# Retention stage rescheduled head by head, with value projection groups, branch loads and slot counts rearranged around it

A Trainium2 kernel in Tile, reviewed for correctness before it was run.

## The reference

~~~python
import jax, jax.numpy as jnp
from jax import lax
import numpy as np
D_MODEL = 2048
BATCH = 1
SEQ = 512
DEPTH = 1
RET_HEADS = 8
RET_QK_DIM = 128
RET_V_DIM = 128
RET_QK_WIDTH = RET_HEADS * RET_QK_DIM
RET_WIDTH = RET_HEADS * RET_V_DIM
CONV_WIDTH = D_MODEL // 2
CONV_GROUPS = 8
CONV_K = 3
CHUNK = 128
N_BRANCH = 2
ROPE_BASE = 10000.0
EPS = 1e-6
COL_SIZES = (RET_QK_WIDTH, RET_QK_WIDTH, RET_WIDTH, RET_WIDTH,
             CONV_WIDTH, CONV_WIDTH, CONV_WIDTH, CONV_WIDTH,
             N_BRANCH * D_MODEL)
COL_SPLITS = tuple(int(c) for c in np.cumsum(COL_SIZES)[:-1])
IN_COLS = int(sum(COL_SIZES))
BRANCH_WIDTH = RET_WIDTH
kernel_name = "hybrid_retention_shortconv_gated_block"
def rmsnorm(x, gain):
    xf = x.astype(jnp.float32)
    y = xf * lax.rsqrt(jnp.mean(xf * xf, axis=-1, keepdims=True) + EPS)
    return (y * gain.astype(jnp.float32)).astype(x.dtype)
def rotary(x):
    s, dh = x.shape[1], x.shape[-1]
    pos = jnp.arange(s, dtype=jnp.float32)
    inv_freq = ROPE_BASE ** (-jnp.arange(0, dh, 2, dtype=jnp.float32) / dh)
    ang = pos[:, None] * inv_freq[None, :]
    cos = jnp.cos(ang)[None, :, None, :]
    sin = jnp.sin(ang)[None, :, None, :]
    xf = x.astype(jnp.float32)
    x1, x2 = jnp.split(xf, 2, axis=-1)
    return jnp.concatenate([x1 * cos - x2 * sin, x2 * cos + x1 * sin], axis=-1)
def retention_dir(q, k, v, log_gamma, strict):
    b, h, s, dk = q.shape
    dv = v.shape[-1]
    n = s // CHUNK
    qc = q.reshape(b, h, n, CHUNK, dk)
    kc = k.reshape(b, h, n, CHUNK, dk)
    vc = v.reshape(b, h, n, CHUNK, dv)
    pos = jnp.arange(CHUNK, dtype=jnp.float32)
    diff = pos[:, None] - pos[None, :]
    mask = (diff > 0) if strict else (diff >= 0)
    lg = log_gamma[:, None, None]
    decay = jnp.where(mask[None], jnp.exp(jnp.where(mask, diff, 0.0)[None] * lg), 0.0)
    scores = jnp.einsum('bhncd,bhnld->bhncl', qc, kc) * decay[None, :, None]
    intra = jnp.einsum('bhncl,bhnle->bhnce', scores, vc)
    k_w = jnp.exp((CHUNK - pos)[None, :] * log_gamma[:, None])
    kv = jnp.einsum('bhncd,hc,bhnce->bhnde', kc, k_w, vc)
    chunk_decay = jnp.exp(CHUNK * log_gamma)[None, :, None, None]
    def step(state, kv_n):
        return chunk_decay * state + kv_n, state
    _, states = lax.scan(step, jnp.zeros((b, h, dk, dv), jnp.float32), jnp.moveaxis(kv, 2, 0))
    states = jnp.moveaxis(states, 0, 2)
    q_w = jnp.exp(pos[None, :] * log_gamma[:, None])
    cross = jnp.einsum('bhncd,hc,bhnde->bhnce', qc, q_w, states)
    return (intra + cross).reshape(b, h, s, dv)
def bidirectional_retention(q, k, v, logit_fwd, logit_bwd):
    lg_f = jax.nn.log_sigmoid(logit_fwd.astype(jnp.float32))
    lg_b = jax.nn.log_sigmoid(logit_bwd.astype(jnp.float32))
    fwd = retention_dir(q, k, v, lg_f, strict=False)
    flip = lambda t: jnp.flip(t, axis=2)
    bwd = flip(retention_dir(flip(q), flip(k), flip(v), lg_b, strict=True))
    return fwd + bwd
def short_conv_centred(u, w):
    rhs = w[:, None, :].astype(u.dtype)
    return lax.conv_general_dilated(
        u, rhs, window_strides=(1,), padding=[(CONV_K // 2, CONV_K // 2)],
        dimension_numbers=('NWC', 'WIO', 'NWC'), feature_group_count=u.shape[-1])
def setup_inputs(seed: int = 0) -> dict:
    key = jax.random.key(seed)
    ks = jax.random.split(key, 12)
    f32 = jnp.float32
    x = jax.random.normal(ks[0], (BATCH, SEQ, D_MODEL), f32)
    norm_gain = 1.0 + 0.02 * jax.random.normal(ks[1], (DEPTH, D_MODEL), f32)
    w_in = jax.random.normal(ks[2], (DEPTH, D_MODEL, IN_COLS), f32) * D_MODEL ** -0.5
    base_logit = jnp.log(2.0 ** (5.0 + jnp.arange(RET_HEADS, dtype=f32)) - 1.0)
    decay_logit_fwd = base_logit[None] + 0.1 * jax.random.normal(ks[3], (DEPTH, RET_HEADS), f32)
    decay_logit_bwd = base_logit[None] + 0.1 * jax.random.normal(ks[4], (DEPTH, RET_HEADS), f32)
    ret_gn_gain = 1.0 + 0.02 * jax.random.normal(ks[5], (DEPTH, RET_WIDTH), f32)
    conv_w = jax.random.normal(ks[6], (DEPTH, CONV_K, CONV_WIDTH), f32) * CONV_K ** -0.5
    w_branch = jax.random.normal(ks[7], (DEPTH, N_BRANCH, BRANCH_WIDTH, D_MODEL), f32) * BRANCH_WIDTH ** -0.5
    w_out = jax.random.normal(ks[8], (DEPTH, D_MODEL, D_MODEL), f32) * D_MODEL ** -0.5
    final_gain = 1.0 + 0.02 * jax.random.normal(ks[9], (D_MODEL,), f32)
    return {"x": x, "norm_gain": norm_gain, "w_in": w_in,
            "decay_logit_fwd": decay_logit_fwd, "decay_logit_bwd": decay_logit_bwd,
            "ret_gn_gain": ret_gn_gain, "conv_w": conv_w, "w_branch": w_branch,
            "w_out": w_out, "final_gain": final_gain}
def reference(x, norm_gain, w_in, decay_logit_fwd, decay_logit_bwd, ret_gn_gain,
              conv_w, w_branch, w_out, final_gain):
    b, s, _ = x.shape
    for layer in range(DEPTH):
        h = rmsnorm(x, norm_gain[layer])
        proj = jnp.einsum('bsd,df->bsf', h, w_in[layer])
        q, k, v, g_ret, c_b, c_c, c_x, g_conv, merge_logits = jnp.split(proj, COL_SPLITS, axis=-1)
        q = rotary(q.reshape(b, s, RET_HEADS, RET_QK_DIM))
        k = rotary(k.reshape(b, s, RET_HEADS, RET_QK_DIM)) * (RET_QK_DIM ** -0.5)
        v = v.reshape(b, s, RET_HEADS, RET_V_DIM).astype(jnp.float32)
        to_bhsd = lambda t: jnp.transpose(t, (0, 2, 1, 3))
        o = bidirectional_retention(to_bhsd(q), to_bhsd(k), to_bhsd(v),
                                    decay_logit_fwd[layer], decay_logit_bwd[layer])
        o = jnp.transpose(o, (0, 2, 1, 3))
        o = o * lax.rsqrt(jnp.mean(o * o, axis=-1, keepdims=True) + EPS)
        o = o.reshape(b, s, RET_WIDTH) * ret_gn_gain[layer].astype(jnp.float32)
        branch_ret = (o * jax.nn.silu(g_ret.astype(jnp.float32))).astype(x.dtype)
        conv = short_conv_centred(c_c * c_x, conv_w[layer])
        branch_conv = c_b * conv * jax.nn.silu(g_conv)
        branches = jnp.stack([branch_ret, branch_conv], axis=2)
        up = jnp.einsum('bsnf,nfd->bsnd', branches, w_branch[layer])
        gates = jax.nn.sigmoid(merge_logits.reshape(b, s, N_BRANCH, D_MODEL))
        merged = jnp.sum(gates * up, axis=2)
        out = jnp.einsum('bsd,de->bse', merged, w_out[layer])
        x = x + out.astype(x.dtype)
    return rmsnorm(x, final_gain)
_drawn_inputs = setup_inputs
def setup_inputs(seed=0):
    import zlib
    import numpy as np
    out = dict(_drawn_inputs(seed))
    spreads = {}
    factors = {'norm_gain': 3.16, 'ret_gn_gain': 8.0, 'final_gain': 2.784}
    for name, (base, spread) in spreads.items():
        noise = np.random.default_rng([zlib.crc32(name.encode()), seed]).standard_normal(out[name].shape)
        drawn = base * np.exp(spread * noise) if base else spread * noise
        out[name] = __import__('jax').numpy.asarray(drawn.astype(out[name].dtype))
    for name, factor in factors.items():
        out[name] = (out[name] * factor).astype(out[name].dtype)
    return out
~~~

## The kernel before

This version passed the check below.

Parts that the change does not touch are left out, as marked.

~~~python
from contextlib import ExitStack
import numpy as np
import concourse.bass as bass
import concourse.tile as tile
from concourse import mybir
from concourse.masks import make_identity
from concourse._compat import with_exitstack
F32 = mybir.dt.float32
F32R = mybir.dt.float32r
I32 = mybir.dt.int32
AF = mybir.ActivationFunctionType
ALU = mybir.AluOpType
PSUM = bass.MemoryType.PSUM
P = 128
S = 512
D = 2048
H = 8
KT = D // P
NT = S // P
BW = 1024
EPS = 1e-6
TW = S + (NT - 1) * P
OFF = (NT - 1) * P
# ... lines 24 to 39 left out
):
# ... lines 41 to 43 left out
    const = ctx.enter_context(tc.tile_pool(name="const", bufs=1))
    big = ctx.enter_context(tc.tile_pool(name="big", bufs=1))
    tpp = ctx.enter_context(tc.tile_pool(name="tp", bufs=3, reuse_waits="tile"))
    WF = 7 * 256
    dr = ctx.enter_context(tc.tile_pool(name="dr", bufs=1, space=bass.MemoryType.DRAM))
    psx = ExitStack()
    pools = {"ps": psx.enter_context(tc.tile_pool(name="psA", bufs=2, space=PSUM))}
    def acc_tile():
        return pools["ps"].tile([P, 2, S], F32, name="acc", tag="acc")
    def T():
        return tpp.tile([P, 2, S], F32, name="T", tag="T")
    warm = const.tile([P, 1], F32, name="warm")
    nc.gpsimd.memset(warm, 0.0)
    nc.scalar.activation(warm, warm, AF.Copy)
    NG, GG, CW = KT, BW // P, 3 * BW // P
    NROW = GG + CW
    colp = const.tile([P, NG + NROW], F32, name="colp")
    lg = const.tile([P, 2, H], F32, name="lg")
    XC = D // S
    ssx = const.tile([P, NT, XC], F32, name="ssx")
    gate_d = dr.tile([2, KT, P, S], F32, name="gate_d")
    ret_d = dr.tile([GG, P, S], F32, name="ret_d")
    conv_d = dr.tile([GG, P, S], F32, name="conv_d")
    m1_d = dr.tile([KT, P, S], F32, name="m1_d")
    k_d = dr.tile([H, P, S], F32, name="k_d")
    q_d = dr.tile([H, P, S], F32, name="q_d")
    g_d = dr.tile([H, P, S], F32, name="g_d")
    v_d = dr.tile([H // 2, P, NT * 2 * P], F32, name="v_d")
    a21_d = dr.tile([2, KT // 2, P, 256], F32R, name="a21_d")
    hx = ExitStack()
    rsx = ExitStack()
    rsp = rsx.enter_context(tc.tile_pool(name="rsp", bufs=1, side="right", reuse_waits="tile"))
    rsrow = rsp.tile([P, S], F32, name="rsrow")
    rot = rsp.tile([P, 2, S], F32, name="rot")
    pools["wp"] = hx.enter_context(tc.tile_pool(name="wp", bufs=3, side="right", reuse_waits="tile"))
    RS = -8192.0
# ... lines 80 to 95 left out
    def load(pc, lo=0, hi=None):
        a, b = pc["dims"]
        if lo == 0:
            if pc.get("x4"):
                pc["F"] = fin["lr"].tile([P, WF], F32, name="raw", tag="raw4")
            else:
                pc["F"] = pools["wp"].tile([P, pools.get("WF", WF)], F32, name="raw", tag="raw", bufs=3)
            pc["raw"] = pc["F"][:, : a * b].rearrange("p (a b) -> p a b", a=a)
        pin(nc.sync.dma_start(out=pc["raw"][:, lo:hi], in_=pc["src"][:, lo:hi]))
    def split(pc, lo=0, hi=None):
        a, b = pc["dims"]
        if lo == 0:
            fl = []
            for n, k in (("whi", 3), ("wlo", 2)):
                if pc.get("last", 8) < 8 - k:
                    fl.append(fin[n][pc["last"]])
                else:
                    fl.append(pools["wp"].tile([P, pools.get("WF", WF)], F32R, name=n, tag=n, bufs=k))
            if pc.get("forms"):
                sums(pc)
                pc["w"] = fl
                split_to(fl[0], fl[1], pc["F"])
                return
            pc["w"] = [f[:, : a * b].rearrange("p (a b) -> p a b", a=a) for f in fl]
        split_to(pc["w"][0][:, lo:hi], pc["w"][1][:, lo:hi], pc["raw"][:, lo:hi])
    def sums(pc):
        f = pc["F"]
        low = f[:, 0:512].rearrange("p (r c x) -> p r c x", r=2, c=2)
        b12 = f[:, 512:1024].rearrange("p (r c x) -> p r c x", r=2, c=2)[:, :, 1, :]
        s = f[:, 1024:].rearrange("p (f r x) -> p f r x", f=3, r=2)
        b21, b22 = low[:, :, 0, :], low[:, :, 1, :]
        diag = bass.AP(b22.tensor, b22.offset, [b22.ap[0], [256, 2], [384, 2], [1, P]])
        both21 = b21.unsqueeze(2).broadcast_to([P, 2, 2, P])
        nc.vector.tensor_tensor(s[:, 0:2].rearrange("p f r x -> p r f x"), diag, both21, op=ALU.add)
        nc.vector.tensor_tensor(b21, s[:, 1], b22, op=ALU.add)
        nc.vector.tensor_tensor(s[:, 2], b21, b12, op=ALU.add)
    def split_to(hi, lo, src):
        pin(nc.scalar.activation(hi, src, AF.Copy))
        pin(nc.vector.tensor_tensor(lo, src, hi.bitcast(F32), op=ALU.subtract))
    def mm3(acc, l, r, start, stop, **kw):
        (lh, ll), (rh, rl) = l, r
        pin(nc.tensor.matmul(acc, lh, rh, start=start, stop=False, **kw))
        pin(nc.tensor.matmul(acc, lh, rl, start=False, stop=False, **kw))
        pin(nc.tensor.matmul(acc, ll, rh, start=False, stop=stop, **kw))
    background = []
    later = []
    def split_upto(n):
        while state["split"] < min(n, state["limit"]):
            split(pieces[state["split"]])
            state["split"] += 1
    def run(upto):
        while state["used"] < upto:
            i = state["used"]
            while state["loaded"] < min(i + 4, state["limit"]):
                load(pieces[state["loaded"]])
                state["loaded"] += 1
            split_upto(i + (3 if i >= XC - 1 else 1))
            pieces[i]["use"](pieces[i])
            state["used"] += 1
            for x in later:
                x[0] -= 1
            while later and later[0][0] < 0:
                later.pop(0)[1]()
            if background:
                for f in background.pop(0):
                    f()
    win = w_in[0].rearrange("(k p) c -> p k c", p=P)
    def group(src, nk, rhs, post, mid=None, ahead=None):
        st = {}
        for q in range(nk // 4):
            def use(pc, q=q):
                if q == 0:
                    st["acc"] = acc_tile()
                    if ahead:
                        ahead()
                wh, wl = pc["w"]
                first = bool(mid) and q == 0
                for n in range(8):
                        j, k = (n % 2, n // 2) if first else (n // 4, n % 4)
                        kt = 4 * q + k
                        c = slice(j * P, (j + 1) * P)
                        for t, r in rhs(kt):
                            mm3(
                                st["acc"][:, j, t : t + r.shape[2]],
                                (wh[:, k, c], wl[:, k, c]),
# ... lines 181 to 184 left out
                            )
                        if n == 1 and mid:
                            mid(q)
                if q == nk // 4 - 1:
                    post(st["acc"])
            pieces.append({"dims": (4, 256), "src": src[:, 4 * q : 4 * q + 4, :], "use": use})
    def group_s(src, post):
        st = {}
# ... lines 193 to 197 left out
        for q in range(KT // 4):
            def use(pc, q=q):
                if q == 0:
                    tiles = [fin["p4"].tile([P, 2, S], F32, name="acc", tag="acc") for _ in range(2)]
                    st["acc"] = tiles if state["banks"] else tiles[::-1]
                    state["banks"] += 1
                for n, (bank, half, b, a) in enumerate(order):
                    acc = st["acc"][bank // 2][:, bank % 2, half * 256 : half * 256 + 256]
                    for r in range(2):
                        x = token_form(a, q + 4 * r)
                        mm3(
                            acc,
                            [weight_form(w, b, r) for w in pc["w"]],
                            (x[:, 0], x[:, 1]),
                            q == 0 and r == 0 and n in seen,
                            q == KT // 4 - 1 and r == 1,
                            skip_group_check=True,
                        )
                if q == KT // 4 - 1:
                    post(combine(*st["acc"]))
            rows = src.rearrange("p (i q) c -> p i q c", q=4)[:, :, q, :]
            pieces.append({"dims": (4, 256), "src": rows, "use": use, "forms": True})
    def weight_form(w, name, r):
        at = {"v": 0, "b22": 128, "b11": 512, "b12": 640}
        if name in at:
            o = 256 * r + at[name]
        else:
            o = 1024 + 256 * "zuw".index(name) + 128 * r
        return w[:, o : o + 128]
    def token_form(name, j):
        if name in ("a11", "a12", "a22"):
            return h_part(j + 8 * (name[2] == "1"), 256 * (name[1] == "2"))
        i = ("d6", "d4", "a1", "a7").index(name)
        return part["forms"][j % 4][:, :, j // 4, i, :]
    def combine(x, y):
        t = T()
        flat = t.rearrange("p j (i s) -> p (j i) s", i=2)
        halves = lambda v: v.rearrange("p (i s) -> p i s", i=2)
        o = state["banks"] % 2 * 2 * S
        s, d = [halves(fin["sd"][:, o + i * S : o + i * S + S]) for i in range(2)]
# ... lines 238 to 244 left out
        nc.vector.tensor_tensor(flat[:, 0:4:3, :], d, halves(y[:, 1, :]), op=ALU.add)
        return t
    def token_forms(j):
        f4 = T().rearrange("p k (i s) -> p (k i) s", i=2)
        add = lambda o, x: nc.vector.tensor_tensor(o, x[:, 0].bitcast(F32), x[:, 1].bitcast(F32), op=ALU.add)
        for n, (kt, t) in enumerate(((8 + j, 0), (8 + j, 256))):
            add(f4[:, n], h_part(kt, t))
# ... lines 252 to 258 left out
        split_to(fm[:, 0, j // 4], fm[:, 1, j // 4], g)
    def group_tok(src, post):
        st = {}
        for q in range(KT // 4):
            def use(pc, q=q):
                if q == 0:
# ... lines 265 to 267 left out
                for t in range(NT):
                    for k in range(4):
# ... lines 270 to 272 left out
                        mm3(
                            av[:, t, :],
                            (x[:, 0, c], x[:, 1, c]),
                            (wh[:, k, :], wl[:, k, :]),
                            kt == 0 and t % 2 == 0,
                            kt == KT - 1,
                            skip_group_check=True,
                        )
                if q == KT // 4 - 1:
                    post(st["acc"])
            pieces.append({"dims": (4, 256), "src": src[:, 4 * q : 4 * q + 4, :], "use": use})
    h1 = big.tile([P, 2, KT // 2, S], F32R, name="h1", tag="h1")
    h00 = big.tile([P, 2, KT // 2, 256], F32R, name="h00", tag="h00")
    hold = {}
    def h_part(kt, t):
        j = kt % 8
        if kt < 8:
            return h1[:, :, j, t : t + 256]
        return hold["h10"](j) if t else h00[:, :, j, :]
    def h_rows(kt):
        if kt < 8:
            return [(0, h1[:, :, kt, :])]
        return [(0, h_part(kt, 0)), (256, h_part(kt, 256))]
    part = {}
    rps = {}
    def tmp(n="tmp"):
        return rps["sb"].tile([P, S], F32, name=n, tag="tmp", bufs=5)
    xst = ExitStack()
    xp = xst.enter_context(tc.tile_pool(name="xp", bufs=2, side="right", reuse_waits="tile"))
    rows = xp.tile([NROW, P], F32, name="rows", bufs=1)
    grow = xp.tile([NG, P], F32, name="grow", bufs=1)
    nc.scalar.dma_start(out=grow, in_=norm_gain[0].rearrange("(a p) -> a p", p=P))
    lraw = xp.tile([P, 2, H], F32, name="lraw", bufs=1)
    ident = xp.tile([P, P], F32, name="ident", bufs=1)
    make_identity(nc, ident)
    onesf = xp.tile([P, P], F32, name="onesf", bufs=1)
    nc.gpsimd.memset(onesf, 1.0 / P)
    xb = [xp.tile([P, 2, NT, S], F32, name=f"xb{i}", tag="xb") for i in range(2)]
    xc = [xb[c // 2][:, c % 2] for c in range(XC)]
    def load_x(c, lo=0, hi=S):
        for t in range(NT):
            pin(nc.sync.dma_start(out=xc[c][:, t, lo:hi], in_=xs[t][:, c * S + lo : c * S + hi]))
    def split_k(k):
        if k % 2:
            split(pieces[0], k - 1, k + 1)
    def transpose_x(c, then=None):
        for k in range(NT):
            kt = c * NT + k
            pt = xps.tile([P, S], F32, name="xtp")
# ... lines 322 to 334 left out
    def square_x(c):
        for t in range(NT):
            junk = xp.tile([P, S], F32, name="junk", tag="junk")
# ... lines 338 to 343 left out
    def rms_x():
        a = const.tile([P, NT], F32, name="msx")
        nc.vector.tensor_reduce(a, ssx, axis=mybir.AxisListType.X, op=ALU.add)
        nc.vector.tensor_scalar(a, a, 1.0 / D, EPS, op0=ALU.mult, op1=ALU.add)
        rs = const.tile([P, NT], F32, name="rsx")
# ... lines 349 to 352 left out
        sp = xps.tile([P, S], F32, name="xtp")
# ... lines 354 to 359 left out
        for i in range(2):
            nc.vector.tensor_tensor(rot[:, i, :], rot[:, i, :], rsrow, op=ALU.mult)
        return rs
    def log_decays():
        l16 = lraw.rearrange("p a h -> p (a h)")
# ... lines 365 to 384 left out
    def both(row):
        return row.unsqueeze(1).broadcast_to([P, 2, S])
    def pair(d, i):
        return d[2 * i : 2 * i + 2].rearrange("d p s -> p d s")
    def rotary_post(d, i):
        def post(acc):
            if "rs" not in rps:
                rps["rs"] = rms_x()
            sw = T()
            r = T() if acc.tensor.name.startswith("acc") else acc
            nc.scalar.activation(sw[0:64], acc[64:128], AF.Copy)
            nc.scalar.activation(sw[64:128], acc[0:64], AF.Copy)
# ... lines 397 to 399 left out
            nc.gpsimd.dma_start(out=pair(d, i), in_=r)
        return post
    def v_post(i):
        def post(acc):
            v = T().rearrange("p a b -> p (a b)")
            av = acc.rearrange("p b (u c) -> p (b u) c", u=2)
            for t in range(NT):
                nc.scalar.activation(v[:, t * 256 : t * 256 + 256], av[:, t, :], AF.Copy, scale=rps["rs"][:, t : t + 1])
            nc.gpsimd.dma_start(out=v_d[i], in_=v)
        return post
    def g_post(i):
        def post(t):
# ... lines 412 to 414 left out
            for j in range(2):
                c = colp[:, NG + 2 * i + j : NG + 2 * i + j + 1]
                nc.vector.scalar_tensor_tensor(sg[:, j], t[:, j], c, sg[:, j], op0=ALU.mult, op1=ALU.mult)
            nc.gpsimd.dma_start(out=pair(g_d, i), in_=sg)
        return post
    SCALE = float(np.float32(P) ** np.float32(-0.5))
    def decay_table(h):
        tb = rps["sb"].tile([P, TW], F32, name="tb", bufs=1)
        dist = rps["dist"]
        nc.vector.tensor_scalar(tb, dist, lg[:, 1, h : h + 1], None, op0=ALU.mult)
        nc.vector.scalar_tensor_tensor(tb, dist, lg[:, 0, h : h + 1], tb, op0=ALU.mult, op1=ALU.min)
        nc.scalar.activation(tb, tb, AF.Exp)
        heads[h]["tb"] = tb
    def score(h, m):
        hd = heads[h]
        (qh, ql), (kh, kl) = hd["q"], hd["k"]
        sp = rps["p"].tile([P, S], F32, name="sp", tag="sp")
        c = slice(m * P, (m + 1) * P)
        mm3(sp, (kh[:, c], kl[:, c]), (qh, ql), True, True)
        s = tmp()
        o0 = OFF - m * P
        nc.vector.scalar_tensor_tensor(s, sp, SCALE, hd["tb"][:, o0 : o0 + S], op0=ALU.mult, op1=ALU.mult)
        sh = rps["sb"].tile([P, S], F32R, name="sh", bufs=3)
        sl = rps["sb"].tile([P, S], F32R, name="sl", bufs=3)
        split_to(sh, sl, s)
        hd["s", m] = (sh, sl)
    def outp(h, m):
        hd = heads[h]
        if m == 0:
            hd["o"] = rps["p"].tile([P, S], F32, name="op", tag="op")
        vh, vl = hd["v"]
        mm3(hd["o"], (vh[:, m, h % 2, :], vl[:, m, h % 2, :]), hd["s", m], m == 0, m == NT - 1)
    def square(h):
        hd = heads[h]
        sq = tmp()
        nc.scalar.activation(sq, hd["o"], AF.Square)
        sh = rps["sb"].tile([P, S], F32R, name="sh", bufs=3)
        sl = rps["sb"].tile([P, S], F32R, name="sl", bufs=3)
        nc.vector.tensor_copy(sh, sq)
        nc.vector.tensor_tensor(sl, sq, sh.bitcast(F32), op=ALU.subtract)
        hd["sq"] = (sh, sl)
    def rms_o(h):
        hd = heads[h]
        sh, sl = hd["sq"]
        mp = rps["p"].tile([P, S], F32, name="sp", tag="sp")
        ones = rps["ones"]
        nc.tensor.matmul(mp, ones, sh, start=True, stop=False)
        nc.tensor.matmul(mp, ones, sl, start=False, stop=True)
        a = tmp()
        nc.vector.tensor_scalar(a, mp, EPS, None, op0=ALU.add)
        y = tmp()
        nc.scalar.activation(y, a, AF.Ln)
        nc.scalar.activation(y, y, AF.Exp, scale=-0.5)
        hd["a"], hd["y"] = a, y
    def finish(h):
        hd = heads[h]
        a, y = hd["a"], hd["y"]
        t = tmp()
        nc.vector.scalar_tensor_tensor(t, y, -0.5, y, op0=ALU.mult, op1=ALU.mult)
        nc.vector.tensor_tensor(t, t, a, op=ALU.mult)
# ... lines 475 to 477 left out
        if h < 4:
            nc.gpsimd.dma_start(out=ret_d[h], in_=y)
        else:
            split_to(rps["br0"][:, 0, h], rps["br0"][:, 1, h], y)
    def fetch(i):
        v = T()
        nc.gpsimd.dma_start(out=v.rearrange("p a b -> p (a b)"), in_=v_d[i])
        heads[2 * i, "v"] = v
    def split_v(i):
        sb = rps["sb"]
        v = heads[2 * i, "v"].rearrange("p a (t e) -> p (a t) e", t=4)
        hi = sb.tile([P, NT, 2, P], F32R, name="vh", bufs=1)
        lo = sb.tile([P, NT, 2, P], F32R, name="vl", bufs=1)
        split_to(hi.rearrange("p t j e -> p (t j) e"), lo.rearrange("p t j e -> p (t j) e"), v)
        for h in (2 * i, 2 * i + 1):
            heads.setdefault(h, {})["v"] = (hi, lo)
    def fetch_head(h):
        hd = heads.setdefault(h, {})
        for n, d in (("k", k_d), ("q", q_d)):
            hd[n + "f"] = rps["sb"].tile([P, S], F32, name="st", tag="st", bufs=2)
            nc.gpsimd.dma_start(out=hd[n + "f"], in_=d[h])
    def split_head(h):
        hd = heads[h]
        for n in ("k", "q"):
            hi = rps["sb"].tile([P, S], F32R, name=n + "h")
            lo = rps["sb"].tile([P, S], F32R, name=n + "l")
            split_to(hi, lo, hd[n + "f"])
            hd[n] = (hi, lo)
    def fetch_g(h):
        heads[h]["g"] = rps["sb"].tile([P, S], F32, name="g", tag="g", bufs=1)
        nc.gpsimd.dma_start(out=heads[h]["g"], in_=g_d[h])
    def open_branch():
        br0 = rps["br0"] = big.tile([P, 2, GG, S], F32R, name="br0", tag="h1")
        brs[0] = lambda kt: [(0, br0[:, :, kt, :])]
        for i in range(2):
            load_branch(0, i)
    def retention_program():
        L = lambda f, *v: (lambda: f(*v))
        steps = [[] for _ in range(6 * (H // 2) + 3)]
        for i in range(H // 2):
            a, b = 2 * i, 2 * i + 1
            own = [
                [L(split_v, i), L(split_head, a), L(decay_table, a), L(fetch_head, b)],
                [L(score, a, 0), L(score, a, 1)],
                [L(outp, a, 0), L(outp, a, 1), L(score, a, 2), L(score, a, 3), L(fetch_g, a)],
                [L(outp, a, 2), L(outp, a, 3), L(square, a), L(split_head, b), L(decay_table, b)],
                [L(score, b, 0), L(score, b, 1), L(rms_o, a)] + ([L(fetch, i + 1), L(fetch_head, a + 2)] if b + 1 < H else []),
                [L(outp, b, 0), L(outp, b, 1), L(score, b, 2), L(score, b, 3), L(finish, a), L(fetch_g, b)],
                [L(outp, b, 2), L(outp, b, 3), L(square, b)],
                [L(rms_o, b)],
                [L(finish, b)],
            ]
            for k, s in enumerate(own):
                steps[6 * i + k] += s
        steps[16].insert(0, open_branch)
        n = 21
        return [[]] + [sum(steps[k * len(steps) // n : (k + 1) * len(steps) // n], []) for k in range(n)]
    hTf = h_rows
    def cols(base, i):
        return win[:, :, base + 256 * i : base + 256 * i + 256]
    for i in range(4):
        kp = rotary_post(k_d, i)
        if i == 0:
            kl = lambda acc, kp=kp: background.extend([[], [lambda: kp(acc)]])
            group(cols(BW, i), KT, hTf, kl, mid_x)
        else:
            group(cols(BW, i), KT, hTf, kp)
    for i in range(2):
        group_tok(cols(2 * BW, i), v_post(i))
    n_a = len(pieces)
    wb = [w_branch[0, n].rearrange("(k p) c -> p k c", p=P) for n in range(2)]
    def gate_post(i):
        n, d = i // 8, i % 8
        def post(t):
            nc.vector.tensor_tensor(t, t, both(rsrow), op=ALU.mult)
            nc.scalar.activation(t, t, AF.Sigmoid)
            nc.gpsimd.dma_start(out=pair(gate_d[n], d), in_=t)
        return post
    cs = {}
    def conv_posts(i):
        def cc_post(t):
            cs["u"] = t
        def cx_post(t):
            u = cs["u"]
            nc.vector.tensor_tensor(u, u, t, op=ALU.mult)
            rs2 = T()[:, 0, :]
            nc.vector.tensor_tensor(rs2, rsrow, rsrow, op=ALU.mult)
            nc.vector.tensor_tensor(u, u, both(rs2), op=ALU.mult)
            y = cs["y"] = t
            for j in range(2):
                col = [colp[:, NG + GG + k * GG + 2 * i + j : NG + GG + k * GG + 2 * i + j + 1] for k in range(3)]
# ... lines 569 to 580 left out
        def cg_post(t):
# ... lines 582 to 586 left out
            nc.gpsimd.dma_start(out=conv_d[2 * i : 2 * i + 2].rearrange("d p s -> p d s"), in_=t)
        return ((1, cc_post), (2, cx_post), (0, cb_post), (3, cg_post))
    others = [(cols(0, i), rotary_post(q_d, i)) for i in range(4)] + [(cols(3 * BW, i), g_post(i)) for i in range(4)]
    others += [(cols(8 * BW, i), gate_post(i)) for i in list(range(8, 16)) + list(range(8))]
    for i in range(BW // 256):
        for n, (off, post) in enumerate(conv_posts(i)):
            group_s(cols((4 + off) * BW, i), post)
            for _ in range((1, 2, 1, 2)[n]):
                group_s(*others.pop(0))
    assert not others
    n_s = len(pieces)
    for i in range(n_a + 4, n_s, 4):
        pieces[i]["x4"] = True
    mT = []
    ms = {}
    def load_gate(i):
        g = T()
        nc.gpsimd.dma_start(out=g, in_=pair(gate_d[1], i))
        ms["g", i] = g
    def conv_up_post(i):
        def post(acc):
            t = ms["g", i]
            nc.vector.tensor_tensor(t, acc, t, op=ALU.mult)
            nc.gpsimd.dma_start(out=pair(m1_d, i), in_=t)
        return post
    def slot(n, i):
        return rps["stg"][:, n, i % 2]
    def load_merge(i):
        nc.gpsimd.dma_start(out=slot(0, i), in_=pair(gate_d[0], i))
        nc.gpsimd.dma_start(out=slot(1, i), in_=pair(m1_d, i))
    def ret_up_post(i):
        def post(acc):
            t = slot(0, i)
            nc.vector.tensor_tensor(t, acc, t, op=ALU.mult)
            nc.vector.tensor_tensor(t, t, slot(1, i), op=ALU.add)
            k = slice(2 * i, 2 * i + 2)
            split_to(mT[0][:, k, :], mT[1][:, k, :], t)
            if i + 2 < D // 256:
                load_merge(i + 2)
        return post
    def up_group(n, i, post):
        c = slice(i * 256, (i + 1) * 256)
        if n == 1:
            ahead = lambda: load_gate(i)
            group(wb[n][:, :, c], BW // P, lambda kt: brs[n](kt), post, ahead=ahead)
        else:
            group(wb[n][:, :, c], BW // P, lambda kt: brs[n](kt), post)
    for n in range(2):
        up_group(1, n, conv_up_post(n))
    for i in range(2, 4):
        group_tok(cols(2 * BW, i), v_post(i))
        up_group(1, i, conv_up_post(i))
    for i in range(4, 8):
        up_group(1, i, conv_up_post(i))
    n_r = len(pieces)
    for i in range(D // 256):
        up_group(0, i, ret_up_post(i))
    n_up = len(pieces)
    def load_branch(n, i):
        d = (ret_d, conv_d)[n]
        t = T()
        nc.gpsimd.dma_start(out=t, in_=pair(d, i))
        k = slice(2 * i, 2 * i + 2)
        hi, lo = (bt[i][:, 0], bt[i][:, 1]) if n else (rps["br0"][:, 0, k, :], rps["br0"][:, 1, k, :])
        split_to(hi, lo, t)
    wo = w_out[0].rearrange("(k p) c -> p k c", p=P)
    NE = D // S
    def out_tile(e, t, acc, c0=0, w=S):
        c = slice(e * S + c0, e * S + c0 + w)
        y = fin["y"][t]
        nc.vector.tensor_tensor(y[:, c], acc, y[:, c], op=ALU.add)
        i = e + (c0 > 0)
        junk = fin["pool"].tile([P, S], F32, name="junk", tag="junk", bufs=1)
        nc.scalar.activation(junk[:, :w], y[:, c], AF.Square, accum_out=fin["ss"][:, t, i : i + 1])
        a = fin["a"][:, t : t + 1]
        if c.stop < D:
            nc.vector.tensor_scalar(a, fin["ss"][:, t, i : i + 1], 1.0 / D, EPS if i == 0 else a, op0=ALU.mult, op1=ALU.add)
            nc.gpsimd.tensor_tensor(y[:, c], y[:, c], fin["g"][:, c], op=ALU.mult)
            return
        nc.vector.tensor_scalar(a, fin["ss"][:, t, i : i + 1], 1.0 / D, a, op0=ALU.mult, op1=ALU.add)
        rs = fin["rs"][:, t : t + 1]
        rsqrt_col(fin["pool"], a, rs, fin["t"][:, t : t + 1])
        def put(lo, hi):
            nc.sync.dma_start(out=outs[t][:, lo:hi], in_=y[:, lo:hi])
        k = [0, 384, 768, 1280, D]
        nc.scalar.activation(y[:, k[0] : k[1]], y[:, k[0] : k[1]], AF.Copy, scale=rs)
# ... lines 673 to 680 left out
    def out_group(e):
        st, cut = {}, []
        last = e == NE - 1
        for q in range(KT // 2):
            def use(pc, q=q):
                if q == 0 and not last:
                    pool = fin["ps2"] if e % 2 == 0 else pools["ps"]
                    st["acc"] = [pool.tile([P, 2, S], F32, name="acc", tag="acc") for _ in range(2)]
                st[q] = pc["w"]
                if not last:
                    for t in range(NT):
                        for k in range(2):
                            kt = 2 * q + k
                            c = slice(t * P, (t + 1) * P)
                            mm3(
# ... lines 696 to 698 left out
                                kt == 0,
                                kt == KT - 1,
                            )
                    if q == KT // 2 - 1:
                        for t in range(NT):
                            out_tile(e, t, st["acc"][t // 2][:, t % 2, :])
                elif q == KT // 2 - 1:
                    for t in range(NT):
                        c = slice(t * P, (t + 1) * P)
                        w = S if t < NT - 1 else S // 2
                        for b in range(S // w):
                            acc = acc_tile()
                            f = slice(b * w, (b + 1) * w)
                            for kt in range(KT):
                                wh, wl = st[kt // 2]
                                mm3(
# ... lines 715 to 717 left out
                                    kt == 0,
                                    kt == KT - 1,
                                )
                            out_tile(e, t, acc[:, 0, :w], b * w, w)
            pc = {"dims": (2, S), "src": wo[:, 2 * q : 2 * q + 2, e * S : (e + 1) * S], "use": use}
            if last:
                pc["last"] = q
            cut.append(pc)
        return cut
    NX = 5
    cuts = [out_group(e) for e in range(NE)]
    for e in range(NE - 1):
        for q, pc in enumerate(cuts[e]):
            pieces.append(pc)
            if e == NE - 2 and 1 <= q <= NX:
                pieces.append(cuts[-1][q - 1])
    pieces.extend(cuts[-1][NX:])
    state["limit"] = n_s
    h10x = ExitStack()
    h10p = h10x.enter_context(tc.tile_pool(name="h10", bufs=1, reuse_waits="tile"))
    h10 = h10p.tile([P, 2, KT // 2, 256], F32R, name="h10")
    hold["h10"] = lambda j: h10[:, :, j, :]
    load_x(0, 0, S // 2)
    load(pieces[0], 0, 2)
# ... lines 742 to 744 left out
    ps_x = tc.tile_pool(name="xps", bufs=4, space=PSUM)
    xps = ps_x.__enter__()
    for _ in range(3):
        cp = xps.tile([P, S], F32, name="xtp")
        for t in range(NT):
            pin(nc.tensor.transpose(cp[:, t * P : (t + 1) * P], ident, ident))
    cp = xps.tile([P, S], F32, name="xtp")
# ... lines 752 to 765 left out
    run(XC - 1)
    split_upto(XC + 1)
    square_x(XC - 1)
    run(XC)
    state["full"] = True
    run(XC + 1)
    cp = xps.tile([P, S], F32, name="xtp")
    nc.tensor.transpose(cp[:, :NROW], rows, ident[:NROW, :NROW])
    nc.vector.tensor_copy(colp[:, NG:], cp[:, :NROW])
    log_decays()
    ps_x.__exit__(None, None, None)
    xst.close()
    for z in range(2):
        nc.gpsimd.dma_start(out=a21_d[z].rearrange("j p s -> p j s"), in_=h10[:, z])
    fms = ExitStack()
    fm = [
        fms.enter_context(tc.tile_pool(name=f"fm{i}", bufs=1, side="right", reuse_waits="tile")).tile(
            [P, 2, 2, 4, 256], F32R, name="fm"
        )
        for i in (3, 2, 1, 0)
    ]
    part["forms"] = fm[::-1]
    for j in range(KT // 2):
        background.extend([[lambda j=j: token_forms(j)], []])
    run(n_a)
    while background:
        for f in background.pop(0):
            f()
    psx.close()
    h10x.close()
    with tc.tile_pool(name="p4", bufs=4, space=PSUM) as p4:
        fin["p4"] = p4
        lr = ctx.enter_context(tc.tile_pool(name="lr", bufs=1, reuse_waits="tile"))
        fin["lr"] = lr
        fin["sd"] = lr.tile([P, 2 * WF], F32, name="sd", tag="ev")
        run(n_s)
    fms.close()
    hx.close()
    pools["ps"] = ctx.enter_context(tc.tile_pool(name="psR", bufs=2, space=PSUM))
    pools["wp"] = ctx.enter_context(tc.tile_pool(name="wpR", bufs=3, reuse_waits="tile"))
    pools["WF"] = 1024
    bbx = ExitStack()
    bb = bbx.enter_context(tc.tile_pool(name="bb", bufs=1, reuse_waits="tile"))
    bt = [bb.tile([P, 2, 2, S], F32R, name=f"b{i}") for i in range(4)]
    brs[1] = lambda kt: [(0, bt[kt // 2][:, :, kt % 2, :])]
    state["limit"] = len(pieces)
    for _ in range(3):
        load(pieces[state["loaded"]])
        state["loaded"] += 1
    for i in range(4):
        load_branch(1, i)
    split_upto(n_s + 2)
    while later:
        later.pop(0)[1]()
    rsx.close()
    ha = lr.tile([P, 2, 7, 256], F32R, name="h10", tag="ev")
    hb = lr.tile([P, WF], F32R, name="h10b", tag="raw4")
    hb = hb[:, :512].rearrange("p (z j s) -> p z j s", z=2, j=1)
    hold["h10"] = lambda j: hb[:, :, 0] if j == 7 else ha[:, :, j]
    for z in range(2):
        nc.gpsimd.dma_start(out=ha[:, z], in_=a21_d[z, 0:7].rearrange("j p s -> p j s"))
        nc.gpsimd.dma_start(out=hb[:, z], in_=a21_d[z, 7:8].rearrange("j p s -> p j s"))
    ret = ExitStack()
    rps["sb"] = ret.enter_context(tc.tile_pool(name="ret", bufs=2, side="right", reuse_waits="tile"))
    rps["p"] = ret.enter_context(tc.tile_pool(name="rps", bufs=2, space=PSUM))
    dist = rps["dist"] = rps["sb"].tile([P, TW], F32, name="dist", bufs=1)
    ones = rps["ones"] = rps["sb"].tile([P, P], F32R, name="ones", bufs=1)
    onesf = rps["sb"].tile([P, P], F32, name="onesf", bufs=1)
    nc.gpsimd.memset(onesf, 1.0 / P)
    nc.vector.tensor_copy(ones, onesf)
    nc.gpsimd.iota(dist, pattern=[[1, TW]], base=-OFF, channel_multiplier=-1, allow_small_or_imprecise_dtypes=True)
    fetch(0)
    fetch_head(0)
    background.extend(retention_program())
    run(n_r - 2)
    while background:
        for f in background.pop(0):
            f()
    rps["stg"] = big.tile([P, 2, 2, 2, S], F32, name="stg", tag="h00")
    for i in range(2):
        load_merge(i)
    run(n_r)
    ret.close()
    bbx.close()
    mp = ctx.enter_context(tc.tile_pool(name="mp", bufs=1, side="right", reuse_waits="tile"))
    mTb = mp.tile([P, 2, KT, S], F32R, name="mT")
    mT.extend([mTb[:, 0], mTb[:, 1]])
    run(n_up)
    fp = ctx.enter_context(tc.tile_pool(name="fin", bufs=1, reuse_waits="tile"))
    fin["pool"] = fp
    fin["ps2"] = ctx.enter_context(tc.tile_pool(name="ps2", bufs=2, space=PSUM))
    y = big.tile([P, NT, D], F32, name="y", tag="h1")
    fin["y"] = [y[:, t] for t in range(NT)]
    fin["g"] = big.tile([P, D], F32, name="fgain", tag="h00")
    wx = lr.tile([P, 2 * WF], F32R, name="whi", tag="ev")
    wy = lr.tile([P, WF], F32R, name="whi3", tag="raw4")
    fin["whi"] = [wx[:, 1024 * i : 1024 * i + 1024] for i in range(3)] + [wy[:, :1024]] + [fp.tile([P, 1024], F32R, name="whi4")]
    fin["wlo"] = [tpp.tile([P, 1024], F32R, name="wlo", tag="T") for _ in range(3)]
    fin["wlo"] += [fp.tile([P, 1024], F32R, name=f"wlo{i}") for i in range(3)]
    fin["ss"] = fp.tile([P, NT, NE + 1], F32, name="fss")
    for n in ("a", "rs", "t"):
        fin[n] = fp.tile([P, NT], F32, name=f"f{n}")
    nc.gpsimd.dma_start(out=fin["g"], in_=final_gain.partition_broadcast(P))
    nc.gpsimd.tensor_scalar(fin["g"], fin["g"], 1.0 / RS, None, op0=ALU.mult)
    for t in range(NT):
        nc.gpsimd.dma_start(out=fin["y"][t], in_=xs[t])
    run(len(pieces))
_INS = [
    "x", "norm_gain", "w_in", "decay_logit_fwd", "decay_logit_bwd", "ret_gn_gain",
    "conv_w", "w_branch", "w_out", "final_gain",
]
_OUTS = [((1, 512, 2048), "float32")]
def _rope():
    inv = np.float32(10000.0) ** (-np.arange(0, P, 2, dtype=np.float32) / np.float32(P))
    ang = inv[:, None] * np.arange(S, dtype=np.float32)[None, :]
    c, s = np.cos(ang), np.sin(ang)
    return np.stack([np.concatenate([c, c]), np.concatenate([-s, s])]).astype(np.float32)
def kernel(**inputs):
    import concourse.bacc as _bacc
# ... lines 885 to 890 left out
    for name, a in zip(_INS + ["rope"], given):
        arrays[f"in_{name}_dram"] = a
        args.append(nc.dram_tensor(f"in_{name}_dram", a.shape, _mybir.dt.from_np(a.dtype), kind="ExternalInput").ap())
    for i, (shape, dtype) in enumerate(_OUTS):
        dt = _mybir.dt.from_np(np.dtype(dtype))
        args.append(nc.dram_tensor(f"out_{i}_dram", shape, dt, kind="ExternalOutput").ap())
    with _tile.TileContext(nc) as tc:
        hybrid_block_kernel(tc, *args)
    r = _run(nc, [arrays], core_ids=[0])
    got = tuple(r.results[0][f"out_{i}_dram"] for i in range(len(_OUTS)))
    return got[0]
~~~

## The change

The retention work becomes a software pipeline with one head every three weight pieces, so that scores, output products, normalisation and the final gating of neighbouring heads overlap with the projection matmuls. One value group moves from before the Strassen-like section to after it, which lengthens the cover to 28 pieces and matches the 28 remaining retention steps. Score halves get five slots, paid for by giving the split q and k tiles one slot each. Token forms are produced in the order their consumers need, the conv branch loads join the background steps, and the unused `later` queue is removed.

~~~diff
--- before.py
+++ after.py
@@ -137,9 +137,8 @@
         pin(nc.tensor.matmul(acc, lh, rh, start=start, stop=False, **kw))
         pin(nc.tensor.matmul(acc, lh, rl, start=False, stop=False, **kw))
         pin(nc.tensor.matmul(acc, ll, rh, start=False, stop=stop, **kw))
     background = []
-    later = []
     def split_upto(n):
         while state["split"] < min(n, state["limit"]):
             split(pieces[state["split"]])
             state["split"] += 1
@@ -151,12 +150,8 @@
                 state["loaded"] += 1
             split_upto(i + (3 if i >= XC - 1 else 1))
             pieces[i]["use"](pieces[i])
             state["used"] += 1
-            for x in later:
-                x[0] -= 1
-            while later and later[0][0] < 0:
-                later.pop(0)[1]()
             if background:
                 for f in background.pop(0):
                     f()
     win = w_in[0].rearrange("(k p) c -> p k c", p=P)
@@ -433,10 +428,10 @@
         mm3(sp, (kh[:, c], kl[:, c]), (qh, ql), True, True)
         s = tmp()
         o0 = OFF - m * P
         nc.vector.scalar_tensor_tensor(s, sp, SCALE, hd["tb"][:, o0 : o0 + S], op0=ALU.mult, op1=ALU.mult)
-        sh = rps["sb"].tile([P, S], F32R, name="sh", bufs=3)
-        sl = rps["sb"].tile([P, S], F32R, name="sl", bufs=3)
+        sh = rps["sb"].tile([P, S], F32R, name="sh", bufs=5)
+        sl = rps["sb"].tile([P, S], F32R, name="sl", bufs=5)
         split_to(sh, sl, s)
         hd["s", m] = (sh, sl)
     def outp(h, m):
         hd = heads[h]
@@ -447,10 +442,10 @@
     def square(h):
         hd = heads[h]
         sq = tmp()
         nc.scalar.activation(sq, hd["o"], AF.Square)
-        sh = rps["sb"].tile([P, S], F32R, name="sh", bufs=3)
-        sl = rps["sb"].tile([P, S], F32R, name="sl", bufs=3)
+        sh = rps["sb"].tile([P, S], F32R, name="sh", bufs=5)
+        sl = rps["sb"].tile([P, S], F32R, name="sl", bufs=5)
         nc.vector.tensor_copy(sh, sq)
         nc.vector.tensor_tensor(sl, sq, sh.bitcast(F32), op=ALU.subtract)
         hd["sq"] = (sh, sl)
     def rms_o(h):
@@ -498,10 +493,10 @@
             nc.gpsimd.dma_start(out=hd[n + "f"], in_=d[h])
     def split_head(h):
         hd = heads[h]
         for n in ("k", "q"):
-            hi = rps["sb"].tile([P, S], F32R, name=n + "h")
-            lo = rps["sb"].tile([P, S], F32R, name=n + "l")
+            hi = rps["sb"].tile([P, S], F32R, name=n + "h", bufs=1)
+            lo = rps["sb"].tile([P, S], F32R, name=n + "l", bufs=1)
             split_to(hi, lo, hd[n + "f"])
             hd[n] = (hi, lo)
     def fetch_g(h):
         heads[h]["g"] = rps["sb"].tile([P, S], F32, name="g", tag="g", bufs=1)
@@ -512,27 +507,29 @@
         for i in range(2):
             load_branch(0, i)
     def retention_program():
         L = lambda f, *v: (lambda: f(*v))
-        steps = [[] for _ in range(6 * (H // 2) + 3)]
-        for i in range(H // 2):
-            a, b = 2 * i, 2 * i + 1
+        steps = [[] for _ in range(3 * H + 5)]
+        for h in range(H):
+            i = h // 2
             own = [
-                [L(split_v, i), L(split_head, a), L(decay_table, a), L(fetch_head, b)],
-                [L(score, a, 0), L(score, a, 1)],
-                [L(outp, a, 0), L(outp, a, 1), L(score, a, 2), L(score, a, 3), L(fetch_g, a)],
-                [L(outp, a, 2), L(outp, a, 3), L(square, a), L(split_head, b), L(decay_table, b)],
-                [L(score, b, 0), L(score, b, 1), L(rms_o, a)] + ([L(fetch, i + 1), L(fetch_head, a + 2)] if b + 1 < H else []),
-                [L(outp, b, 0), L(outp, b, 1), L(score, b, 2), L(score, b, 3), L(finish, a), L(fetch_g, b)],
-                [L(outp, b, 2), L(outp, b, 3), L(square, b)],
-                [L(rms_o, b)],
-                [L(finish, b)],
+                [L(split_head, h), L(decay_table, h)] + ([L(fetch_head, h + 1)] if h + 1 < H else []),
+                [L(score, h, 0), L(score, h, 1)],
+                [L(score, h, 2), L(score, h, 3), L(fetch_g, h)],
+                [L(outp, h, 0), L(outp, h, 1)],
+                [L(outp, h, 2), L(outp, h, 3), L(square, h)],
+                [],
+                [L(rms_o, h)],
+                [L(finish, h)],
             ]
+            if h % 2 == 0:
+                own[1].insert(0, L(split_v, i))
+            elif h + 1 < H:
+                own[1].append(L(fetch, i + 1))
             for k, s in enumerate(own):
-                steps[6 * i + k] += s
-        steps[16].insert(0, open_branch)
-        n = 21
-        return [[]] + [sum(steps[k * len(steps) // n : (k + 1) * len(steps) // n], []) for k in range(n)]
+                steps[3 * h + k] = s + steps[3 * h + k] if k == 3 else steps[3 * h + k] + s
+        steps[17].insert(0, open_branch)
+        return steps
     hTf = h_rows
     def cols(base, i):
         return win[:, :, base + 256 * i : base + 256 * i + 256]
     for i in range(4):
@@ -541,10 +538,9 @@
             kl = lambda acc, kp=kp: background.extend([[], [lambda: kp(acc)]])
             group(cols(BW, i), KT, hTf, kl, mid_x)
         else:
             group(cols(BW, i), KT, hTf, kp)
-    for i in range(2):
-        group_tok(cols(2 * BW, i), v_post(i))
+    group_tok(cols(2 * BW, 0), v_post(0))
     n_a = len(pieces)
     wb = [w_branch[0, n].rearrange("(k p) c -> p k c", p=P) for n in range(2)]
     def gate_post(i):
         n, d = i // 8, i % 8
@@ -630,14 +626,13 @@
             ahead = lambda: load_gate(i)
             group(wb[n][:, :, c], BW // P, lambda kt: brs[n](kt), post, ahead=ahead)
         else:
             group(wb[n][:, :, c], BW // P, lambda kt: brs[n](kt), post)
-    for n in range(2):
-        up_group(1, n, conv_up_post(n))
-    for i in range(2, 4):
-        group_tok(cols(2 * BW, i), v_post(i))
+    group_tok(cols(2 * BW, 1), v_post(1))
+    for i in range(2):
         up_group(1, i, conv_up_post(i))
-    for i in range(4, 8):
+        group_tok(cols(2 * BW, i + 2), v_post(i + 2))
+    for i in range(2, 8):
         up_group(1, i, conv_up_post(i))
     n_r = len(pieces)
     for i in range(D // 256):
         up_group(0, i, ret_up_post(i))
@@ -784,9 +779,9 @@
         )
         for i in (3, 2, 1, 0)
     ]
     part["forms"] = fm[::-1]
-    for j in range(KT // 2):
+    for j in (0, 4, 1, 5, 2, 6, 3, 7):
         background.extend([[lambda j=j: token_forms(j)], []])
     run(n_a)
     while background:
         for f in background.pop(0):
@@ -811,13 +806,9 @@
     state["limit"] = len(pieces)
     for _ in range(3):
         load(pieces[state["loaded"]])
         state["loaded"] += 1
-    for i in range(4):
-        load_branch(1, i)
     split_upto(n_s + 2)
-    while later:
-        later.pop(0)[1]()
     rsx.close()
     ha = lr.tile([P, 2, 7, 256], F32R, name="h10", tag="ev")
     hb = lr.tile([P, WF], F32R, name="h10b", tag="raw4")
     hb = hb[:, :512].rearrange("p (z j s) -> p z j s", z=2, j=1)
@@ -835,17 +826,22 @@
     nc.vector.tensor_copy(ones, onesf)
     nc.gpsimd.iota(dist, pattern=[[1, TW]], base=-OFF, channel_multiplier=-1, allow_small_or_imprecise_dtypes=True)
     fetch(0)
     fetch_head(0)
-    background.extend(retention_program())
+    steps = retention_program()
+    for f in steps.pop(0):
+        f()
+    for i in range(4):
+        steps[i // 2].append(lambda i=i: load_branch(1, i))
+    background.extend(steps)
     run(n_r - 2)
-    while background:
-        for f in background.pop(0):
-            f()
     rps["stg"] = big.tile([P, 2, 2, 2, S], F32, name="stg", tag="h00")
     for i in range(2):
         load_merge(i)
     run(n_r)
+    while background:
+        for f in background.pop(0):
+            f()
     ret.close()
     bbx.close()
     mp = ctx.enter_context(tc.tile_pool(name="mp", bufs=1, side="right", reuse_waits="tile"))
     mTb = mp.tile([P, 2, KT, S], F32R, name="mT")
~~~

## The check

The check is the build for the chip, then a run in the instruction-level simulator with its race detector on. The run must end, and the outputs must be finite and agree with the reference within bounds. The ways it can end:

A. it passes
B. a data race: two accesses to the same memory (SBUF, PSUM or DRAM) that nothing orders, a PSUM bank conflict among them
C. a semaphore race: a wait that different increments can meet, or an increment or clear that is not ordered with a wait and can change what the wait sees
D. deadlock or hang: instructions wait on each other for ever, whether the build finds the cycle, the simulator stops, or the run times out
E. NaN or inf turns up in an output or on the way
F. wrong values: finite, but they differ from the reference by more than the check allows
G. a read of memory that was never written or still holds another tile's data, or an access out of bounds
H. the build refuses the kernel: no space, an operand or instruction that the hardware rules do not allow, or a check of the builder such as low-precision accumulation
I. the chip stops the program with an error

## The review, before the run

**Step and piece counts.** `steps` has 3·8+5 = 29 entries, and the highest index used is 3·7+7 = 28. One entry is popped and run at once, which leaves 28. Pieces from n_s to n_r are V1 (4), up0 (2), V2 (4), up1 (2), V3 (4) and up2 to up7 (12), also 28. Original step s therefore runs after piece n_s+s−1. `run(n_r - 2)` leaves only rms_o(7) and finish(7), which `run(n_r)` executes before `ret.close()` and before `br0` is read.

**DRAM hand-offs.**
- v_post(1), (2) and (3) run in pieces n_s+3, n_s+9 and n_s+15. fetch(1), (2) and (3) sit in steps 4, 10 and 16, which run straight after those pieces. The margin is zero, but write precedes read in code, so Tile sees the dependency on `v_d`.
- finish(3), step 16, writes `ret_d[3]`. `open_branch` is first in step 17.
- conv_d is complete before n_s. `load_branch(1, i)` runs after pieces n_s and n_s+1, and up0 first reads `bt` at n_s+4.

**Tag reuse.** V3's last read of h1 is piece n_s+13, and `br0` takes tag `h1` after piece n_s+16. V1 now needs `ha` and `hb` at once; their loads are emitted before the run.

**Slots, in code order.**
- sh/sl: the sequence is sq(h−1), s(h,0) to s(h,3), which makes five live. rms_o(h−1) and outp(h,0..1) in step 3h+3, then outp(h,2..3) in step 3h+4, free all five before square(h) writes. Five fits exactly.
- kh, kl, qh, ql and tb (one each): scores end in step 3h+2, and the next split_head and decay_table come in 3h+3.
- vh/vl (one): in step 6i+1 the previous odd head's outp(·,2..3) comes before split_v(i), because earlier heads' work is already in the list.
- st (two): fetch_head(h+1) follows split_head(h).
- op (two): o(h) lives from 3h+3 to 3h+7, o(h+1) starts at 3h+6, o(h+2) at 3h+9.
- tmp (five): only a and y cross a step boundary.
- T (three): the worst point is step 17, with v3, gate 2 and one branch tile. The second branch tile follows the first one's split.

**Least trusted: tag `g`, one slot.** fetch_g(h+1) is in step 3h+5, but finish(h), the last reader of g(h), is in step 3h+7. The old program always issued finish first. The new write therefore has to wait for a reader that comes later in the code.

The release of g(h) depends on finish(h). That needs square(h), rms_o(h), o(h) and g(h), and none of these needs g(h+1). fetch_g is an unpinned gpsimd DMA, so other ready work can pass it. Moving each fetch_g(h+1) just behind finish(h) gives a legal order that respects the data, the visible `pin` calls and every tag's write order. It costs overlap; it is not a cycle, and it cannot overwrite g(h) early.

**Space.** sh and sl grow from 6 to 10 tiles of 2 KiB; q and k halves shrink from 8 to 4. The sum is unchanged. PSUM is psR 2×2 banks plus sp 2 plus op 2, which is 8 banks.

**First phase.** n_a drops from 24 to 20. Fifteen pieces remain after `run(XC + 1)`, and the last token_forms is entry 14, so all are done before h10 closes. The x4 marks move with n_a, and no x4 piece loads before `lr` exists. The new token order touches the same disjoint `fm` slices.

**Second-phase V1.** It uses `rps["rs"]` from the const pool, not `rsrow`, so `rsx.close()` does not hurt it. Its (4, 256) pieces fit the 1024-wide tiles. The start flags of group_tok are untouched: the even t clears each shared bank, and the odd t overwrites where the bits are clear.

**Numerics.** The visible arithmetic is the same per head; only its order in time changes.

**`later`.** No visible line appends to it. A use in an omitted line would be a build error, which is unlikely.

Chances: A 84%, B 2%, C 1%, D 6%, E 1%, F 2%, G 1%, H 3%, I 0%.

Forecast: A.

## The result

The version passed the check.

## An earlier try

An earlier version of this change produced NaN or inf:

~~~text
NonfiniteError: v_d_82 has 131072 nan elements, 100%
~~~

From that version to this one:

~~~diff
--- before.py
+++ after.py
@@ -622,22 +622,21 @@
         return post
     def up_group(n, i, post):
         c = slice(i * 256, (i + 1) * 256)
         if n == 1:
             ahead = lambda: load_gate(i)
             group(wb[n][:, :, c], BW // P, lambda kt: brs[n](kt), post, ahead=ahead)
         else:
             group(wb[n][:, :, c], BW // P, lambda kt: brs[n](kt), post)
     group_tok(cols(2 * BW, 1), v_post(1))
-    for n in range(2):
-        up_group(1, n, conv_up_post(n))
-    for i in range(2, 4):
-        group_tok(cols(2 * BW, i), v_post(i))
+    for i in range(2):
+        up_group(1, i, conv_up_post(i))
+        group_tok(cols(2 * BW, i + 2), v_post(i + 2))
     for i in range(2, 8):
         up_group(1, i, conv_up_post(i))
     n_r = len(pieces)
     for i in range(D // 256):
         up_group(0, i, ret_up_post(i))
     n_up = len(pieces)
     def load_branch(n, i):
         d = (ret_d, conv_d)[n]
         t = T()
~~~

## Which parts matter

Each of these was run through the same check:

- the change without its part at lines 141 to 158 (from `later = []`) of the kernel before: passed the check
- the change without its part at lines 437 to 452 (from `sh = rps["sb"].tile([P, S], F32R, name="sh", bufs=3)`) of the kernel before: passed the check
- the change without its part at lines 502 to 534 (from `hi = rps["sb"].tile([P, S], F32R, name=n + "h")`) of the kernel before: was refused by the build ("ValueError: Not enough space for pool "ret" with 68 kb per partition, max_allocated=0 in MemoryType.SB. There was 62.4375 kb per partition left /   Pool allocated at kernel.py:818 /   line 892, in kernel: hybrid_block_kernel(tc, *args)")

## Why

**The value hand-off through `v_d` decides it.** `run` executes `pieces[i]["use"](pieces[i])` first and then pops one background entry. Step 0 is popped and run before the pieces, so step s runs right after piece n_s+s−1. For odd h below 7, `own[1].append(L(fetch, i + 1))` puts fetch(1), fetch(2) and fetch(3) in steps 4, 10 and 16.

The pieces after n_s are V1 (+0 to +3), up0 (+4, +5), V2 (+6 to +9), up1 (+10, +11) and V3 (+12 to +15). `v_post` runs inside the last piece of each value group, at +3, +9 and +15. Each fetch stands in the step that follows its writer's piece, with no piece to spare, and Tile orders the load behind the store because the store was traced first.

The earlier try shows the slip. Its order was V1, up0, up1, V2, V3, so V2 ended at +11 while fetch(2) still ran after +9. The load of `v_d[2]` was traced before its only write, and Tile adds no dependency that makes a read wait for a later write. The error gives "131072 nan elements, 100%", and 128 × 1024 = 131072 is one `v_d` slice of the four. V1 and V3 end at the same pieces in both orders, so only fetch(2) was wrong. The printed difference between the two versions touches only this piece order.

**The other DRAM hand-off.** finish(3) falls in step 3·3+7 = 16 and writes `ret_d[3]`; `steps[17].insert(0, open_branch)` reads it one step later. Keeping the old index, `steps[16].insert(0, open_branch)`, would put the read ahead of that write in the same list (not run). V3's last read of h1, at +13, also precedes the `br0` tile that takes tag `h1`.

**Space.** The "ret" pool holds sh/sl 20 KiB, q/k halves 8, tmp 10, vh/vl 8, st 4, tb and dist 7, g 2, ones and onesf 1: 60 KiB. Without the part from line 502 the q/k halves go back to 16, which gives the 68 that the build refused against 62.4375. That part also contains the new `retention_program`, so this refusal says nothing about the schedule.

**Slots.** Five sh/sl slots match the five tiles live at once, sq(h−1) and s(h,0) to s(h,3). The run with three slots also passed. There, for h ≥ 1, score(h,2) stands in step 3h+2, and all three slots hold tiles whose readers, rms_o(h−1), outp(h,0) and outp(h,1), stand in step 3h+3. A write that stands before its slot's last reader in the code was therefore not a deadlock here, and five is not needed for this check.

Tag `g` has the same form: fetch_g(h+1) in step 3h+5 stands before finish(h) in step 3h+7. finish(h) needs nothing from g(h+1), so the load can wait for it without a cycle.

**Neutral.** Restoring the `later` lines at 141 to 158 also passed.

**Not settled.** The new token-form order, the moved `load_branch` calls and the moved background drain were not run apart. The actual instruction order around tag `g` is not shown, and no timing is shown.

## On a chip

The `v_d` store and load are separate DMAs from the GpSimd queue, and the Trainium skill's "DMA: Bandwidth & Descriptors" says that sharing a queue does not order them; on a chip the zero-margin hand-offs rest on the completion wait that Tile emits. Whether the new schedule gains any overlap on hardware is not shown.

## The review in hindsight

The forecast was right. The deciding step was the count "v_post(1), (2) and (3) run in pieces n_s+3, n_s+9 and n_s+15", set against fetch in steps 4, 10 and 16, with the remark "The margin is zero, but write precedes read in code". The earlier try failed at exactly this hand-off, two pieces the wrong way.

That place was rightly judged safe. The ranking of doubt can be questioned, since least trust went to "tag `g`, one slot", where by the review's own argument the cost is overlap and there is no cycle. A DRAM read traced before its write gets no wait for that write, so the zero-margin hand-off deserved a sentence on what one other piece order would do.

The space argument, "The sum is unchanged", was right but gave no total; adding up the pool gives 60 KiB, and the build message puts the limit at 62.4375. "Five fits exactly" was also right, though the run with three slots shows that five was not required.

## What to carry to other kernels

When background steps are interleaved with a list of work pieces, write down for each DRAM hand-off the piece that holds the write and the piece after which the read is issued, and check every trip. A read traced before its write gets no wait for that write; in the earlier try it read a whole slice of NaN. When slot counts are traded inside one pool, add up the bytes against the space left. A slot whose last reader comes later in the code than its next writer need not deadlock, so check whether that reader depends on the waiting write, directly, through another slot or through an enforced instruction order.
